# A change to a kernel

A Trainium2 kernel in raw Bass. Each change is traced through the code before it is run; then its result is given, and at the end why.

## The inputs

From the reference program:

~~~python
D_MODEL = 1024
BATCH = 1
SEQ = 256
DEPTH = 4
N_MIXERS = 3
N_A_LAYERS = (DEPTH + 2) // 3
N_B_LAYERS = (DEPTH + 1) // 3
N_C_LAYERS = DEPTH // 3
RMS_EPS = 1e-6
A_EXPAND = 128
A_HEADS = D_MODEL // A_EXPAND
A_HEAD_V = D_MODEL // A_HEADS
A_CHUNK = 64
B_HEAD_DIM = 128
B_HEADS = D_MODEL // B_HEAD_DIM
B_BLOCK = 256
B_TOPK = 3
B_QUERY_BLOCK = 128
REL_BUCKETS = 32
REL_MAX_DISTANCE = 1024
C_WINDOWS = (2, 4, 8, 16)
C_GROUPS = len(C_WINDOWS)
C_GROUP_DIM = D_MODEL // C_GROUPS
D_FF = 4 * D_MODEL
kernel_name = "hybrid_hgrn2_moba_pool_decoder"
_drawn_inputs = setup_inputs
def setup_inputs(seed: int = 0) -> dict:
    key = jax.random.key(seed)
    ks = jax.random.split(key, 16)
    def nrm(k, shape, fan_in):
        return jax.random.normal(k, shape, jnp.float32) * (fan_in ** -0.5)
    def gain(k, shape, s=0.05):
        return 1.0 + s * jax.random.normal(k, shape, jnp.float32)
    return {
        'x': jax.random.normal(ks[0], (BATCH, SEQ, D_MODEL), jnp.float32),
        'norm_mix': gain(ks[1], (DEPTH, D_MODEL)),
        'norm_mlp': gain(ks[2], (DEPTH, D_MODEL)),
        'norm_final': gain(ks[3], (D_MODEL,)),
        'a_w_in': nrm(ks[4], (N_A_LAYERS, D_MODEL, 4 * D_MODEL), D_MODEL),
        'a_lower_bound': jax.random.normal(ks[5], (N_A_LAYERS, A_HEADS * A_EXPAND), jnp.float32),
        'a_head_norm': gain(ks[6], (N_A_LAYERS, A_HEAD_V)),
        'a_w_out': nrm(ks[7], (N_A_LAYERS, D_MODEL, D_MODEL), D_MODEL),
        'b_w_qkv': nrm(ks[8], (N_B_LAYERS, D_MODEL, 3 * D_MODEL), D_MODEL),
        'b_w_out': nrm(ks[9], (N_B_LAYERS, D_MODEL, D_MODEL), D_MODEL),
        'rel_bias': 0.3 * jax.random.normal(ks[10], (REL_BUCKETS, B_HEADS), jnp.float32),
        'c_w_group': nrm(ks[11], (N_C_LAYERS, C_GROUPS, C_GROUP_DIM, C_GROUP_DIM), C_GROUP_DIM),
        'c_scale': gain(ks[12], (N_C_LAYERS, D_MODEL), 0.1),
        'mlp_w1': nrm(ks[13], (DEPTH, D_MODEL, D_FF), D_MODEL),
        'mlp_w2': nrm(ks[14], (DEPTH, D_FF, D_MODEL), D_FF),
    }
def setup_inputs(seed=0):
    import zlib
    import numpy as np
    out = dict(_drawn_inputs(seed))
    spreads = {}
    factors = {'a_lower_bound': 3.053}
    for name, (base, spread) in spreads.items():
        noise = np.random.default_rng([zlib.crc32(name.encode()), seed]).standard_normal(out[name].shape)
        drawn = base * np.exp(spread * noise) if base else spread * noise
        out[name] = __import__('jax').numpy.asarray(drawn.astype(out[name].dtype))
    for name, factor in factors.items():
        out[name] = (out[name] * factor).astype(out[name].dtype)
    return out
~~~

## The kernel

This version passes the check below. Parts that the changes do not touch are left out, as marked.

~~~python
from contextlib import ExitStack
import numpy as np
import concourse.bass as bass
from concourse import mybir
P = 128
ALU = mybir.AluOpType
ACT = mybir.ActivationFunctionType
AX = mybir.AxisListType
F32 = mybir.dt.float32
F32R = mybir.dt.float32r
U8 = mybir.dt.uint8
SEQ, D, DFF, DEPTH, HEADS, BUCKETS = 256, 1024, 4096, 4, 8, 32
KT = D // P
TT = SEQ // P
CH = 512
NCH = DFF // CH
# ... lines 17 to 60 left out
class Chain:
    def __init__(self, eng, sem):
        self.eng, self.own, self.counts, self.last = eng, sem, {}, None
    def did(self, ins, sem=None, value=None):
        key = "own" if sem is None else sem.name
        self.counts[key] = self.counts.get(key, 0) + 1 if value is None else value
        ins.then_inc(self.own if sem is None else sem, 1)
        self.last = (self.own if sem is None else sem, self.counts[key])
    def settle(self):
        if self.last:
            self.eng.wait_ge(*self.last)
def build_decoder(nc, x, norm_mix, norm_mlp, norm_final, a_w_in, a_lower_bound, a_head_norm, a_w_out,
# ... lines 73 to 81 left out
    for layer in range(DEPTH):
# ... lines 83 to 96 left out
    for layer in range(DEPTH):
# ... lines 98 to 104 left out
    with ctx:
        def sb(name, shape, dt=F32):
            return ctx.enter_context(nc.sbuf_tensor(name, shape, dt))
        def sem(name):
            return ctx.enter_context(nc.semaphore(name))
        raw = sb("raw", [P, 2, 2, 2048])
        whi = sb("whi", [P, 2, 2, 2048], F32R)
        wlo = sb("wlo", [P, 2, 2, 2048], F32R)
        xT = sb("xT", [P, KT, SEQ])
        hn = sb("hn", [P, KT, SEQ])
# ... lines 115 to 117 left out
        ident = sb("ident", [P, P])
        ones = sb("ones", [P, P])
# ... lines 120 to 125 left out
        tab = sb("tab", [BUCKETS + 1, HEADS])
# ... lines 127 to 130 left out
        def carve(at, *dims):
            n = int(np.prod(dims))
            v = arena[:, at:at + n]
            names = "abc"[:len(dims)]
            if len(dims) == 1:
                return v
            return v.rearrange(f"p ({' '.join(names)}) -> p {' '.join(names)}", **dict(zip(names[1:], dims[1:])))
        oh = arena_r[:, 0:2048].rearrange("p (a b) -> p a b", a=HEADS)
        ol = arena_r[:, 2048:4096].rearrange("p (a b) -> p a b", a=HEADS)
        scaled = carve(2048, 2, 512)
        act_u = carve(0, 2, 512)
        act_s = carve(1024, 2, 512)
        hh = arena_r[:, 0:2048].rearrange("p (a b c) -> p a b c", a=2, b=4)
        hl = arena_r[:, 2048:4096].rearrange("p (a b c) -> p a b c", a=2, b=4)
        kT = carve(0, HEADS, SEQ)
        qT = carve(2048, HEADS, SEQ)
        v = carve(4096, TT, D)
        lfh = arena_r[:, 0:2048].rearrange("p (a b) -> p a b", a=2)
        lfl = arena_r[:, 2048:4096].rearrange("p (a b) -> p a b", a=2)
        decay_in = carve(6144, 16 * P)
        masks_in = carve(8192, 10, P)
        def by_quad(at):
            return carve(at, 2 * TT * 4 * P).rearrange("p (q t h x) -> p q t h x", q=2, t=TT, h=4)
        kq, qq = by_quad(0), by_quad(2048)
        scratch = [(carve(6144 + 1024 * s, 512), carve(6656 + 1024 * s, 512)) for s in range(2)]
        hn_flat = hn[:, :, :].rearrange("p a b -> p (a b)")
        E = [hn_flat, carve(6144, 2048)]
        pair_ops = [(carve(8192 + 1024 * s, 512), carve(8704 + 1024 * s, 512)) for s in range(2)]
        C0, C1 = carve(10240, D), carve(11264, D)
        att = carve(10240, 4, 3, P)
        cmb = carve(11776, 4, P)
        gate_s = carve(12288, 512)
        gz = [carve(at, 512) for at in (0, 512, 2048, 2560)]
        def halves(flat, at, m, swap):
            if swap:
                at, step = at + 512, m - 512
            else:
                step = m + 512
            return bass.AP(tensor=flat.tensor, offset=flat.offset + at,
                           ap=[list(flat.ap[0]), [2 * m, 256 // m], [step, 2], [1, m]])
        bias = carve(6144, HEADS, SEQ)
        bh = arena_r[:, 0:2048].rearrange("p (a b) -> p a b", a=HEADS)
        bl = arena_r[:, 2048:4096].rearrange("p (a b) -> p a b", a=HEADS)
        probs = carve(8192, 2, 3 * P)
        pT = carve(9216, HEADS, 3 * P)
        flip_in = carve(12416, P)
        bias_row = arena[0:HEADS, 12288:12800]
        gain_rows = arena[0:82, 12288:12288 + P]
        bucket = arena[0:BUCKETS + 1, 4096:4608]
# ... lines 180 to 185 stand in the diff
        lb_a = carve(6144, D)
        hb_pair = ctx.enter_context(nc.psum_tensor("hb", [P, 2, 512], F32))
        hb = [hb_pair[:, i, :] for i in range(2)]
        acc = [ctx.enter_context(nc.psum_tensor(f"acc{i}", [P, 512], F32)) for i in range(4)]
        misc_pair = ctx.enter_context(nc.psum_tensor("misc", [P, 2, 512], F32))
        misc = [misc_pair[:, i, :] for i in range(2)]
        bias_dram = nc.dram_tensor("bias_rows", [HEADS, 2 * SEQ], F32, kind="Internal").ap()
# ... lines 193 to 199 stand in the diff
        low_sb, summed, scaled_done, hh_done, hl_done = (sem("low_sb"), sem("summed"), sem("scaled_done"), sem("hh_done"),
                                                         sem("hl_done"))
        act_chain, dve_chain, pool_chain = sem("act_chain"), sem("dve_chain"), sem("pool_chain")
        const_in, lb_loaded, tab_in, inv_in, x_in, decay_loaded = (sem("const_in"), sem("lb_loaded"), sem("tab_in"), sem("inv_in"), sem("x_in"),
                                    sem("decay_loaded"))
        pool_const, gains_T, gains_sb = sem("pool_const"), sem("gains_T"), sem("gains_sb")
        xT_mm = sem("xT_mm")
        decay_ready = sem("decay_ready")
        gate_act, gate_dve = sem("gate_act"), sem("gate_dve")
        k_tok, kT_mm, kT_sb = sem("k_tok"), sem("kT_mm"), sem("kT_sb")
        lf_ready = sem("lf_ready")
        e_mm, ex_done, p_done, g_mm, g_read, cross_sb = (sem("e_mm"), sem("ex_done"), sem("p_done"),
                                                         sem("g_mm"), sem("g_read"), sem("cross_sb"))
        diag_mm, diag_read, part_done, att_zero = sem("diag_mm"), sem("diag_read"), sem("part_done"), sem("att_zero")
        o_mm, osq_done, oms_mm, ors_done, on_done, oh_done, ol_done = (
            sem("o_mm"), sem("osq_done"), sem("oms_mm"), sem("ors_done"), sem("on_done"), sem("oh_done"),
            sem("ol_done"))
        bias_row_mm, bias_row_sb, bias_out, bias_in, bh_done, bl_done = (
            sem("bias_row_mm"), sem("bias_row_sb"), sem("bias_out"), sem("bias_in"), sem("bh_done"), sem("bl_done"))
        s_mm, smax, sexp, sscaled, p_mm, p_sb = (sem("s_mm"), sem("smax"), sem("sexp"), sem("sscaled"),
                                                 sem("p_mm"), sem("p_sb"))
        silu_done = sem("silu_done")
        band_loaded, yh_done, yl_done, pool_mm = sem("band_loaded"), sem("yh_done"), sem("yl_done"), sem("pool_mm")
        out_mm, out_sb, out_dma = sem("out_mm"), sem("out_sb"), sem("out_dma")
        block = ctx.enter_context(nc.Block())
        def w_k(t, g, kt, lo, hi):
            return t[:, g % 2, kt // 4, kt % 4 * CH + lo:kt % 4 * CH + hi]
        def w_b(t, g, kt, f):
            return t[:, g % 2, kt // 2, kt % 2 * D + f * P:kt % 2 * D + (f + 1) * P]
        def mix_norm(layer):
            return 2 * layer
        def gain_col(n, f):
            if n == 2 * DEPTH:
# ... lines 233 to 236 left out
        def used(g):
            for layer in range(DEPTH):
                for name in ("in", "out", "mlp"):
                    at = first_group.get(f"{name}{layer}")
                    if at is None or g < at:
                        continue
                    k, b = g - at, first_bank[f"{name}{layer}"]
# ... lines 244 to 247 left out
                    elif k == 2 * NCH - 1:
                        found = acc_ready, 4 * (layer + 1), 0
                    elif k > 1 and k % 2 == 0:
                        found = down_done, (NCH - 1) * layer + k // 2, 2
                    else:
                        found = bank_ready, b + 2 * (k if k < 2 else (k + 1) // 2) + 2, 4
            return found
        def o_count(layer):
            return {0: 0, 1: 4, 3: 8}[layer]
        o_banks = [misc[0], misc[1], acc[2], acc[3]]
        ms_banks = [acc[0], acc[1], acc[0], acc[1]]
# ... lines 259 to 264 stand in the diff
            quad, at = divmod(level, 8)
            if at == 7:
                eng.wait_ge(cross_sb, 2 * j + quad + 1)
            else:
                eng.wait_ge(g_read, 14 * j + 7 * quad + at + 1)
        @block.sync
        def _(sp):
# ... lines 272 to 277 left out
            def load(g, src=None):
                for u in range(2):
                    if g >= 2:
                        sp.wait_ge(lo_done, 2 * (g - 2) + u + 1)
# ... lines 282 to 287 left out
            def w2_src(layer, j):
                return [mlp_w2[layer, j * CH + u * 256:j * CH + (u + 1) * 256, :].rearrange("(k p) n -> p k n", p=P)
                        for u in range(2)]
            for layer in range(DEPTH):
                for g in range(first_group[f"in{layer}"], first_group[f"mlp{layer}"]):
# ... lines 293 to 299 left out
                    if layer == 1 and g == first_group["in1"] + 2:
                        sp.wait_ge(bias_out, 16)
                        sp.dma_start(bias, bass.AP(tensor=bias_dram.tensor, offset=0,
                                                   ap=[[1, P], [2 * SEQ, HEADS], [1, SEQ]])).then_inc(bias_in, 16)
# ... lines 304 to 307 left out
                if layer == 2:
                    sp.wait_ge(x_ready, 4 * (2 * layer + 2))
                    sp.dma_start(lb_in, a_lower_bound.rearrange("(a l) d -> a l d", a=1).to_broadcast([P, 2, D]))\
                        .then_inc(lb_loaded, 16)
                with sp.Fori(0, (NCH - 2) // 2) as it:
                    for c in range(4):
                        g = g0 + 3 + c
                        for u in range(2):
                            j = 2 * it + (2 + c // 2 if c % 2 == 0 else 1 + c // 2)
                            if c % 2 == 0:
                                s = mlp_w1[layer, u * 512:(u + 1) * 512, bass.ds(j * CH, CH)]
                            else:
                                s = mlp_w2[layer, bass.ds(j * CH + u * 256, 256), :]
                            s = s.rearrange("(k p) n -> p k n", p=P)
                            sp.wait_ge(lo_done, 8 * it + (2 * (g - 2) + u + 1))
                            sp.dma_start(raw[:, g % 2, u, :].rearrange("p (k n) -> p k n", n=s.shape[2]), s)\
                                .then_inc(raw_in[g % 2][u], 16)
                load(g0 + 2 * NCH - 1, w2_src(layer, NCH - 1))
                if layer == 0:
                    sp.wait_ge(hl_done, 2 * NCH)
                    sp.dma_start(bucket, c_bucket).then_inc(tab_in, 16)
                    sp.dma_start(tab[0:BUCKETS, :], rel_bias).then_inc(tab_in, 16)
                if layer == 1:
                    sp.wait_ge(hl_done, 2 * NCH * 2)
                    sp.dma_start(inv, c_inv.rearrange("(a g) t -> a g t", a=1).to_broadcast([P, 4, SEQ]))\
                        .then_inc(inv_in, 16)
            for t in range(TT):
                sp.wait_ge(out_sb, 2 * (t + 1))
                sp.dma_start(out[0, t * P:(t + 1) * P, :], x_tok[:, t, :]).then_inc(out_dma, 16)
            sp.wait_ge(out_dma, 16 * TT)
        @block.tensor
        def _(pe):
            def ones_mm(n):
                pe.wait_ge(sum_ready, n + 1)
                if n:
                    pe.wait_ge(rstd_ready, n)
                for i in range(2):
                    mm = pe.matmul(ms_bank(n)[:, 0:SEQ], ones[:, :], hn[:, i, :], start=i == 0, stop=i == 1)
# ... lines 346 to 353 stand in the diff
            def norm_steps(n, then=lambda: None):
# ... lines 355 to 360 stand in the diff
                        token_column(n)
                    then()
                return step
            seen = set()
            def need_weights(g, u):
                pe.wait_ge(lo_done, 2 * g + u + 1)
# ... lines 367 to 370 left out
            def mixer_banks(layer, first=0):
                def wait(k):
                    if k >= first + 2:
                        pe.wait_ge(bank_free, free_count(layer) + k - first - 1)
                return wait
            def t_block(g, bank, half, fcol, need, k0=0, k1=KT, x_=(xh, xl)):
                o = bank[:, half * SEQ:(half + 1) * SEQ]
                for kt in range(k0, k1):
# ... lines 379 to 381 left out
                    h, l = (w_k(t, g, kt, fcol * P, (fcol + 1) * P) for t in (whi, wlo))
                    pe.matmul(o, h, x_[0][:, kt, :], start=kt == 0 and half == 0, stop=False,
                              skip_group_check=True)
                    pe.matmul(o, h, x_[1][:, kt, :], start=False, stop=False, skip_group_check=True)
                    mm = pe.matmul(o, l, x_[0][:, kt, :], start=False, stop=kt == KT - 1,
                                   skip_group_check=True)
                return mm
            def w_half(g, bank, t, k0, k1, need):
                for kt in range(k0, k1):
# ... lines 391 to 393 left out
                    h, l = (w_k(x_, g, kt, 0, CH) for x_ in (whi, wlo))
# ... lines 395 to 397 left out
                    mm = pe.matmul(bank[:, :], ls, h, start=False, stop=kt == KT - 1)
                return mm
            def group(kind, g, k, last_read, need, between=lambda: None, banks=hb, x_=(xh, xl),
# ... lines 401 to 415 left out
                for i in range(2):
                    last_read(k + i)
                    for q in range(2):
                        if kind == "T":
                            mm = t_block(g, banks[i], q, 2 * i + q, need, 0, KT, x_)
# ... lines 421 to 425 left out
            def mlp_up(layer, g, lo_at, r_at=None):
                def tile(f, k0, k1):
                    o = out_banks[f]
                    for kt in range(k0, k1):
                        need_x(2 * layer + 1, kt)
                        if f == 0 and kt % 4 == 0:
                            pe.wait_ge(lo_done, lo_at + (kt // 4 + 1))
                        h, l = (w_k(t, g, kt, f * P, (f + 1) * P) for t in (whi, wlo))
                        pe.matmul(o[:, :], h, xhl[:, kt, :, :], start=kt == 0, stop=False, skip_group_check=True)
                        mm = pe.matmul(o[:, 0:SEQ], l, xh[:, kt, :], start=False, stop=kt == KT - 1,
                                       skip_group_check=True)
                    return mm
                if r_at is None:
                    for half in range(2):
                        for f in range(4):
                            if half == 0:
                                pe.wait_ge(x_ready, 4 * (2 * layer + 1) + 1 + f)
                            mm = tile(f, 4 * half, 4 * half + 4)
                            if half and f % 2:
                                mm.then_inc(bank_ready, 1)
                    return
                for i in range(2):
                    pe.wait_ge(summed, r_at + (i - 1))
                    for q in range(2):
# ... lines 450 to 471 stand in the diff
            pe.wait_ge(x_in, 16)
            for f in range(KT):
                for t in range(TT):
                    mm = pe.transpose(acc[f // 2][:, (f % 2 * TT + t) * P:(f % 2 * TT + t + 1) * P],
                                      x_tok[:, t, f * P:(f + 1) * P], ident[:, :])
                if f % 2:
                    mm.then_inc(xT_mm, 1)
            def outputs(weights, p):
                for i in range(2):
                    h = 2 * p + i
                    vt = [v[:, t, h * P:(h + 1) * P] for t in range(TT)]
# ... lines 483 to 487 left out
            for layer in range(DEPTH):
                n = mix_norm(layer)
                g0, b0 = first_group[f"in{layer}"], first_bank[f"in{layer}"]
                need = lambda kt, n=n: need_x(n, kt)
                j = layer // 3
# ... lines 493 to 499 stand in the diff
                        pe.wait_ge(k_tok, 4 * j + 2 * (c // 2) + 2)
                        if c < 2:
                            pe.wait_ge(col_ready, n // 2 + 1)
                        if c >= 2:
                            pe.wait_ge(kT_sb, 4 * j + c - 1)
                        for h in range(2):
                            for t in range(TT):
                                mm = pe.transpose(misc[c % 2][:, (h * TT + t) * P:(h * TT + t + 1) * P],
                                                  v[:, t, (2 * c + h) * P:(2 * c + h + 1) * P], ident[:, :])
                        mm.then_inc(kT_mm, 1)
                    def e_step(i):
# ... lines 511 to 518 left out
                        for k in range(2):
                            h = 4 * (u // 4) + 2 * pair + k
                            o = acc[i % 2][:, k * 256:(k + 1) * 256]
# ... lines 522 to 524 left out
                    def level_product(level):
                        if level >= 2:
                            wait_level_taken(pe, j, level - 2)
                        gb = acc[2 + level % 2]
# ... lines 529 to 534 left out
                    def diagonal_products(quad):
# ... lines 536 to 539 left out
                        for tile in range(TT):
                            gb = acc[tile] if quad else misc[tile]
# ... lines 542 to 545 left out
                    def quad_outputs(quad):
# ... lines 547 to 549 left out
                        for p in (2 * quad, 2 * quad + 1):
                            for i in range(2):
# ... lines 552 to 555 left out
                                mm = pe.matmul(o[:, P:SEQ], v1, att[:, h % 4, 2, :], start=False, stop=True,
                                               skip_group_check=True)
# ... lines 558 to 571 left out
                    def q_steps(quarters=[0]):
                        quarters[0] += 1
                        if quarters[0] == 2:
                            first = 2 if layer == 0 else 0
# ... lines 576 to 603 left out
                    def out_half(k, half):
                        for q in range(2):
                            f = 2 * k + q
                            mm = t_block(go + f // 4, out_banks[k], q, f % 4, need_out, 4 * half, 4 * half + 4, (oh, ol))
# ... lines 608 to 617 left out
                    out_half(1, 0)
                    out_half(2, 0)
                    out_half(3, 0)
                    for k in range(4):
                        out_half(k, 1).then_inc(bank_ready, 1)
# ... lines 623 to 629 stand in the diff
                        if h == 0:
                            pe.wait_ge(bl_done, 1)
                        if h >= 2:
                            pe.wait_ge(sexp, 2 * (h - 1))
                        pe.matmul(s[:, 0:P], flip[:, :], bh[:, h, P:SEQ], start=True, stop=False)
# ... lines 635 to 637 left out
                        pe.matmul(s[:, P:2 * P], ident_r[:, :], bh[:, h, 0:P], start=True, stop=False,
                                  skip_group_check=True)
                        pe.matmul(s[:, P:2 * P], ident_r[:, :], bl[:, h, 0:P], start=False, stop=False,
                                  skip_group_check=True)
                        pe.matmul(s[:, 2 * P:3 * P], ident_r[:, :], bh[:, h, own], start=False, stop=False,
                                  skip_group_check=True)
                        pe.matmul(s[:, 2 * P:3 * P], ident_r[:, :], bl[:, h, own], start=False, stop=False,
                                  skip_group_check=True)
                        mm = pe.matmul(s[:, P:3 * P], qT[:, h, P:SEQ], kT[:, h, :], start=False, stop=True,
                                       skip_group_check=True)
                        mm.then_inc(s_mm, 1)
                    def p_step(h):
# ... lines 650 to 652 left out
                        for q in range(3):
                            mm = pe.transpose(acc[2 + h % 2][:, q * P:(q + 1) * P], probs[:, h % 2, q * P:(q + 1) * P],
                                              ident[:, :])
                        mm.then_inc(p_mm, 1)
                    quarter = [0]
                    def some_steps():
                        h, odd = divmod(quarter[0], 2)
                        if not odd and 0 <= h - 4 < HEADS:
                            s_step(h - 4)
                        if odd and 0 <= h - 5 < HEADS:
                            p_step(h - 5)
# ... lines 664 to 670 stand in the diff
                        group("TTTTWW"[c], g0 + c, 2 * c, bank_wait, need,
                              some_steps if c else norm_steps(n, some_steps), hb if c else acc[0:2], early=c == 0)
                    while quarter[0] < 2 * (HEADS + 5):
                        some_steps()
                    pe.wait_ge(p_sb, HEADS)
# ... lines 676 to 678 left out
                if layer % 3 == 1:
# ... lines 680 to 685 left out
                            need_o(kt)
                    for c in range(2):
                        group("T", go + c, 2 * c, lambda k: None, need_o_once, banks=out_banks[2 * c:2 * c + 2],
                              x_=(oh, ol))
                elif layer % 3 == 2:
# ... lines 691 to 697 stand in the diff
                                for kt in range(2):
                                    f = 2 * (2 * c + i) + kt
                                    need(f)
                                    at = (2 * i + kt) * SEQ
                                    h, l = (w[:, g0 % 2, c, at:at + SEQ] for w in (whi, wlo))
# ... lines 703 to 709 left out
                    for k in range(4):
                        pe.wait_ge(yl_done, 2 * (k // 2) + 2)
                        for i in range(2):
                            f = 2 * k + i
                            o = out_banks[k][:, i * SEQ:(i + 1) * SEQ]
                            for t in range(TT):
                                for y in (yh, yl):
                                    at = 1024 + k % 2 * 512 + t * SEQ
                                    mm = pe.matmul(o, y[:, t, f * P:(f + 1) * P],
                                                   whi[:, g0 % 2, k // 2, at:at + SEQ],
                                                   start=t == 0 and y is yh, stop=t == 1 and y is yl)
                        mm.then_inc(pool_mm, 1)
                g, b = first_group[f"mlp{layer}"], first_bank[f"mlp{layer}"]
                hl0 = 2 * NCH * layer
                mlp_up(layer, g, 2 * g)
                ones_mm(n + 1)
                mlp_up(layer, g + 1, 2 * (g + 1), hl0 + 2)
                mlp_down(layer, g + 2, 0, 2 * (g + 2), hl0, first=True)
                with pe.Fori(0, (NCH - 2) // 2) as it:
                    for c in range(2):
                        mlp_up(layer, g + 3 + 2 * c, 8 * it + 2 * (g + 3 + 2 * c), 4 * it + (hl0 + 4 + 2 * c))
# ... lines 731 to 742 stand in the diff
                    for f in range(4 * c, 4 * c + 4):
                        pe.wait_ge(hn_done, 2 * t + c + 1)
                        mm = pe.transpose(acc[2 * t + c][:, f % 4 * P:(f % 4 + 1) * P],
                                          hn[:, f, t * P:(t + 1) * P], ident[:, :])
                    mm.then_inc(out_mm, 1)
        @block.scalar
        def _(act):
# ... lines 750 to 752 left out
            def split_unit(g, u, it=None, n=2048):
                loads = 16 * (g // 2 + 1)
                act.wait_ge(raw_in[g % 2][u], loads if it is None else 32 * it + loads)
                if g >= 2:
                    signal, at, step = used(g - 2)
                    act.wait_ge(signal, at if it is None else step * it + at)
                act.activation(whi[:, g % 2, u, 0:n], raw[:, g % 2, u, 0:n], ACT.Copy).then_inc(hi_done, 1)
# ... lines 760 to 762 left out
            def take_x(n, between={}):
                for f in range(KT):
                    act.wait_ge(x_ready, 4 * n + f // 2 + 1)
                    if n < 2 * DEPTH:
                        if f == 0 and n == 0:
                            act.wait_ge(gains_sb, 1)
                        act.activation(xh[:, f, :], xT[:, f, :], ACT.Copy, scale=gains[:, gain_col(n, f):gain_col(n, f) + 1])\
                            .then_inc(xh_done, 1)
                    if f in between:
                        between[f]()
                    if f % 4 == 3:
                        fs = slice(f - 3, f + 1)
                        act.activation(hn[:, fs, :], xT[:, fs, :], ACT.Square).then_inc(sq_ready, 1)
            def rms(n):
# ... lines 777 to 779 left out
                ch.did(act.activation(rstd[:, :], ms_bank(n)[:, 0:SEQ], ACT.Ln, scale=1.0 / D, bias=eps_col[:, :]))
                ch.settle()
                act.activation(rstd[:, :], rstd[:, :], ACT.Exp, scale=-0.5).then_inc(rstd_ready, 1)
            take_x(0, {3: lambda: split_unit(0, 0), 5: lambda: split_unit(0, 1)})
# ... lines 784 to 799 left out
            for layer in range(DEPTH):
# ... lines 801 to 807 left out
                if layer % 3 == 0:
# ... lines 809 to 899 left out
                    def o_hi(p):
                        act.wait_ge(on_done, 4 * j + p + 1)
                        act.activation(oh[:, 2 * p:2 * p + 2, :], gz[p].rearrange("p (a b) -> p a b", a=2),
                                       ACT.Copy).then_inc(oh_done, 1)
# ... lines 904 to 963 left out
                elif layer % 3 == 1:
# ... lines 965 to 973 left out
                    def pt_copy(h):
                        act.wait_ge(p_mm, h + 1)
                        act.activation(pT[:, h, :], acc[2 + h % 2][:, 0:3 * P], ACT.Copy).then_inc(p_sb, 1)
                    for k in range(12):
                        if k > 1:
                            split_unit(g0 + 1 + k // 2, k % 2)
                        if k == 2:
                            act.wait_ge(bias_in, 16)
                            act.activation(bh, bias, ACT.Copy).then_inc(bh_done, 1)
# ... lines 983 to 993 left out
                else:
                    act.wait_ge(col_ready, n // 2 + 1)
                    for c in range(2):
                        for t in range(TT):
                            act.wait_ge(bank_ready, b0 + 2 * c + t + 1)
                            act.activation(yh[:, t, c * CH:(c + 1) * CH], acc[2 * c + t][:, :], ACT.Copy,
                                           scale=rcol[:, t:t + 1]).then_inc(yh_done, 1)
                g = first_group[f"mlp{layer}"]
                take_x(n + 1, {} if layer % 3 == 2 else {1: lambda: split_unit(g, 0), 5: lambda: split_unit(g, 1)})
                g, b = first_group[f"mlp{layer}"], first_bank[f"mlp{layer}"]
                r0 = 2 * NCH * layer
                def hidden(par, b_at, r_at, down_at=None, first=False):
                    for i in range(2):
                        act.wait_ge(bank_ready, b_at + (i + 1))
                        if not first:
                            act.wait_ge(hh_done, r_at + (i - 1))
                        act.activation(act_u[:, i, :].rearrange("p (a b) -> p a b", a=2), up_pairs[i][:, :, SEQ:2 * SEQ],
                                       ACT.Copy).then_inc(low_sb, 1)
                        if first and i == 0:
                            rms(n + 1)
                        act.wait_ge(scaled_done, r_at + (i + 1))
                        if not first:
                            act.wait_ge(hl_done, r_at + (i - 1))
                        act.activation(act_s[:, i, :], act_u[:, i, :], ACT.Square)
                        if down_at is not None:
                            act.wait_ge(down_done, down_at)
                        act.activation(hh[:, par, 2 * i:2 * i + 2, :],
# ... lines 1021 to 1023 left out
                hidden(0, b, r0, first=True)
# ... lines 1025 to 1027 left out
                with act.Fori(0, (NCH - 2) // 2) as it:
                    for c in range(2):
                        split(g + 4 + 2 * c, it)
                        hidden(c, 4 * it + (b + 4 + 2 * c), 4 * it + (r0 + 4 + 2 * c),
                               2 * it + ((NCH - 1) * layer + 1 + c))
                        split(g + 5 + 2 * c, it)
                if layer == 2:
                    after_dve()
                    turn(act.activation(lb_in, carve(10240, 2, D), ACT.Exp))
                if g + 2 * NCH < n_groups:
                    if layer == 1:
                        act.wait_ge(band_loaded, 16)
                    split(g + 2 * NCH)
# ... lines 1041 to 1047 stand in the diff
            ch = Chain(dve, dve_chain)
            def split_unit(g, u, it=None, n=2048):
                at = 2 * g + u + 1
                dve.wait_ge(hi_done, at if it is None else 8 * it + at)
                dve.tensor_tensor(wlo[:, g % 2, u, 0:n], raw[:, g % 2, u, 0:n],
                                  whi[:, g % 2, u, 0:n].bitcast(F32), ALU.subtract).then_inc(lo_done, 1)
# ... lines 1054 to 1056 left out
            def take_x(n, update, between={}):
                def lo(f):
                    dve.wait_ge(xh_done, 8 * n + f + 1)
                    ch.did(dve.scalar_tensor_tensor(out=xl[:, f, :], in0=xT[:, f, :],
                                                    scalar=gains[:, gain_col(n, f):gain_col(n, f) + 1],
                                                    in1=xh[:, f, :].bitcast(F32), op0=ALU.mult, op1=ALU.subtract),
# ... lines 1063 to 1076 stand in the diff
                ch.settle()
            dve.wait_ge(pool_const, 6)
            dve.wait_ge(gains_T, 1)
            ch.did(dve.tensor_copy(gains[:, :], misc[1][:, 0:82]), gains_sb)
            ch.settle()
            def start(k):
                dve.wait_ge(xT_mm, k + 1)
                z = acc[k][:, :].rearrange("p (a b) -> p a b", a=2)
                ch.did(dve.tensor_copy(xT[:, 2 * k:2 * k + 2, 0:P], z[:, :, 0:P]))
                ch.did(dve.tensor_copy(xT[:, 2 * k:2 * k + 2, P:SEQ], z[:, :, SEQ - 1:P - 1:-1]), x_ready)
# ... lines 1087 to 1089 left out
            take_x(0, lambda k: None, {2: lambda: split_unit(0, 0), 3: lambda: split_unit(0, 1)})
# ... lines 1091 to 1100 left out
            for layer in range(DEPTH):
                n = mix_norm(layer)
# ... lines 1103 to 1111 left out
                if layer % 3 == 0:
                    def gate_a(c, t):
                        cs = slice(c * CH, (c + 1) * CH)
# ... lines 1115 to 1216 left out
                    def operands(level):
                        quad, lev = divmod(level, 8)
                        e, at = E[level // 2 % 2], 1024 * (level % 2)
# ... lines 1220 to 1313 left out
                    gate_silu_b(3)
                    o_norm(2)
                    o_norm(3)
                    split_unit(out0 + 1, 1)
                    o_lo(2)
# ... lines 1319 to 1325 stand in the diff
                        if h >= 2:
                            dve.wait_ge(sexp, 2 * (h - 1))
                            ch.settle()
                        ch.did(dve.tensor_reduce(small[:, k:k + 1], acc[h % 2][:, 0:P], AX.X, ALU.max))
                        ch.did(dve.tensor_reduce(small[:, k + 1:k + 2], acc[h % 2][:, P:3 * P], AX.X, ALU.max))
# ... lines 1331 to 1342 left out
                    def empty(k):
# ... lines 1344 to 1347 left out
                        z = (hb if c else acc)[i][:, :].rearrange("p (a b) -> p a b", a=2)
                        if c >= 4:
                            ins = dve.tensor_scalar(v[:, i, (c - 4) * CH:(c - 3) * CH], hb[i][:, :],
# ... lines 1351 to 1412 left out
                def hidden(par, r_at, first=False):
                    for i in range(2):
# ... lines 1415 to 1418 left out
                        if first and i == 0:
# ... lines 1420 to 1426 left out
                        dve.tensor_tensor(hl[:, par, 2 * i:2 * i + 2, :],
                                          act_s[:, i, :].rearrange("p (a b) -> p a b", a=2),
                                          hh[:, par, 2 * i:2 * i + 2, :].bitcast(F32), ALU.subtract).then_inc(hl_done, 1)
                split(g + 1)
                hidden(0, r0, first=True)
# ... lines 1432 to 1441 left out
                with dve.Fori(0, (NCH - 2) // 2) as it:
# ... lines 1443 to 1449 left out
                if g + 2 * NCH < n_groups:
                    split(g + 2 * NCH)
                if layer == 2:
                    after_act()
                    ch.settle()
# ... lines 1455 to 1462 stand in the diff
                    for f in (2 * k, 2 * k + 1):
                        col = gain_col(2 * DEPTH, f)
                        ch.did(dve.tensor_scalar(x_gained[:, f, :], xT[:, f, :], gains[:, col:col + 1], None, ALU.mult))
                take_x(n + 2, mlp_out, {k: lambda k=k: gained(k) for k in range(4)} if layer == DEPTH - 1 else {})
            dve.wait_ge(rstd_ready, 2 * DEPTH + 1)
            ch.settle()
            for t, own in ((0, slice(0, P)), (1, slice(SEQ - 1, P - 1, -1))):
                for c in range(2):
                    fs = slice(4 * c, 4 * c + 4)
                    r = rstd[:, own].rearrange("p (a b) -> p a b", a=1).to_broadcast([P, 4, P])
                    ch.did(dve.tensor_tensor(hn[:, fs, t * P:(t + 1) * P], x_gained[:, fs, own], r, ALU.mult), hn_done)
            for t in range(TT):
                for c in range(2):
                    dve.wait_ge(out_mm, 2 * t + c + 1)
                    ch.did(dve.tensor_copy(x_tok[:, t, c * CH:(c + 1) * CH], acc[2 * t + c][:, :]), out_sb)
        @block.gpsimd
        def _(pool):
            ch = Chain(pool, pool_chain)
            ch.did(pool.memset(ident[:, :], 0.0))
# ... lines 1482 to 1484 left out
            ch.did(pool.affine_select(out=ident[:, :], in_=ident[:, :], compare_op=ALU.not_equal, fill=1.0, base=0,
                                      pattern=[[-1, P]], channel_multiplier=1), pool_const)
            ch.settle()
            ch.did(pool.memset(ones[:, :], 1.0), pool_const)
# ... lines 1489 to 1491 left out
            ch.did(pool.memset(tab[BUCKETS:BUCKETS + 1, :], MASKED), pool_const)
# ... lines 1493 to 1497 left out
            ch.did(pool.tensor_copy(ident_r[:, :], ident[:, :]), pool_const)
# ... lines 1499 to 1510 left out
            for layer in range(DEPTH):
# ... lines 1512 to 1516 left out
                if layer == 1:
                    pool.wait_ge(bias_row_sb, 1)
                    pool.dma_start(bias_dram, bias_row).then_inc(bias_out, 16)
# ... lines 1520 to 1542 left out
~~~

## The check

Each version is built for the chip and then run in the instruction-level simulator with its race detector on. The run must end, and the outputs must be finite and agree with the reference within bounds. A version can fail by a data race, a semaphore race, a deadlock, NaN or inf, wrong values, a read of memory that it has not written, or a refusal by the build. The simulator fills memory that was never written with NaN and refuses most reads of bytes that still belong to an earlier tile. The race detector takes semaphore waits and drains, with what follows from them, as order. Queue order serves between TensorE's matmuls and transposes, except in the row-tile case below; on another engine it does not order a compute instruction's write after an earlier compute instruction's read, whatever the distance. It also counts as data races, when nothing orders them, two engines on one PSUM bank and 32-partition quadrant, reads included; two matmuls from different row tiles of one tiling mode into one bank and quadrant; and two Pool instructions in which different Q7 cores both read or both write the same 16 partitions, the cores being counted from each operand's start partition. A wait on an engine's compute instruction covers its earlier compute instructions. Most reads of SBUF or PSUM bytes last written under another tensor's name are refused, padding included.

## Change 1, to the kernel above

~~~diff
--- before.py
+++ after.py
@@ -180,6 +180,7 @@
         yh, yl = (w.rearrange("p (t a) b -> p t (a b)", t=TT) for w in (oh, ol))
         inv = carve(4096, 4, SEQ)
         x_tok = carve(0, TT, D)
+        y_tok = carve(0, 4, CH)
         x_gained = carve(4096, KT, SEQ)
         o_r_at = [hn_flat[:, 512 * p:512 * p + 512] for p in range(4)]
         lb_in = carve(4096, 2, D)
@@ -193,7 +194,7 @@
         raw_in = [[sem(f"raw_in{p}{u}") for u in range(2)] for p in range(2)]
         hi_done, lo_done, down_done = sem("hi_done"), sem("lo_done"), sem("down_done")
         bank_ready, bank_free = sem("bank_ready"), sem("bank_free")
-        acc_ready = sem("acc_ready")
+        acc_ready, y_sb, back_mm = sem("acc_ready"), sem("y_sb"), sem("back_mm")
         x_ready, sq_ready, sum_ready, ms_mm = sem("x_ready"), sem("sq_ready"), sem("sum_ready"), sem("ms_mm")
         rstd_ready, hn_done = sem("rstd_ready"), sem("hn_done")
         xh_done, xl_done, col_mm, col_ready = sem("xh_done"), sem("xl_done"), sem("col_mm"), sem("col_ready")
@@ -259,6 +260,8 @@
         out_banks = [hb[0], hb[1], misc[0], misc[1]]
         up_pairs = [hb_pair, misc_pair]
         def ms_bank(n):
+            if n == 2 * DEPTH:
+                return hb[0]
             return acc[3] if n % 2 else misc[0]
         after_quarter = [(0,), (1,), (2, 3), (4,), (5,), (6, 7), (8,), (9,), (10, 11), (12,), (13,), (14, 15), (), (), (), ()]
         def wait_level_taken(eng, j, level):
@@ -346,8 +349,6 @@
                 mm.then_inc(ms_mm, 1)
             def token_column(n):
                 pe.wait_ge(rstd_ready, n + 1)
-                if n == mix_norm(1):
-                    pe.wait_ge(bias_row_sb, 1)
                 for t in range(TT):
                     mm = pe.transpose(misc[1][:, t * P:(t + 1) * P], rstd[:, t * P:(t + 1) * P], ident[:, :])
                 mm.then_inc(col_mm, 1)
@@ -355,6 +356,8 @@
                 at = [0]
                 def step():
                     at[0] += 1
+                    if at[0] == 1 and n:
+                        back_transposes(n // 2 - 1, 1)
                     if at[0] == 3:
                         ones_mm(n)
                     if at[0] == 4:
@@ -450,22 +453,34 @@
                         mm = tile(2 * i + q, 0, KT)
                     mm.then_inc(bank_ready, 1)
             def mlp_down(layer, g, par, lo_at, hl_at, first=False, last=False):
-                for f in range(KT):
-                    o = acc[f // 2][:, f % 2 * SEQ:(f % 2 + 1) * SEQ]
-                    for kt in range(4):
-                        if f == 0 and kt % 2 == 0:
-                            pe.wait_ge(lo_done, lo_at + (kt // 2 + 1))
-                            pe.wait_ge(hl_done, hl_at + (kt // 2 + 1))
-                        h, l = (w_b(t, g, kt, f) for t in (whi, wlo))
-                        st = first and kt == 0 and f % 2 == 0
-                        pe.matmul(o, h, hh[:, par, kt, :], start=st, stop=False, skip_group_check=True)
-                        pe.matmul(o, h, hl[:, par, kt, :], start=False, stop=False, skip_group_check=True)
-                        mm = pe.matmul(o, l, hh[:, par, kt, :], start=False, stop=last and kt == 3,
-                                       skip_group_check=True)
-                    if last and f % 2:
-                        mm.then_inc(acc_ready, 1)
-                    if not last and f == KT - 1:
-                        mm.then_inc(down_done, 1)
+                for c in range(2):
+                    for t in range(TT):
+                        o = acc[2 * c + t][:, :]
+                        for kt in range(4):
+                            if c == 0 and t == 0 and kt % 2 == 0:
+                                pe.wait_ge(lo_done, lo_at + (kt // 2 + 1))
+                                pe.wait_ge(hl_done, hl_at + (kt // 2 + 1))
+                            at = kt % 2 * D + c * CH
+                            h, l = (w[:, g % 2, kt // 2, at:at + CH] for w in (whi, wlo))
+                            ys, yl = (y[:, par, kt, t * P:(t + 1) * P] for y in (hh, hl))
+                            pe.matmul(o, ys, h, start=first and kt == 0, stop=False, skip_group_check=True)
+                            pe.matmul(o, ys, l, start=False, stop=False, skip_group_check=True)
+                            mm = pe.matmul(o, yl, h, start=False, stop=last and kt == 3, skip_group_check=True)
+                        if last:
+                            mm.then_inc(acc_ready, 1)
+                            if c == 1 and t == 0:
+                                back_transposes(layer, 0)
+                if not last:
+                    mm.then_inc(down_done, 1)
+            def back_transposes(layer, c):
+                pe.wait_ge(y_sb, 4 * layer + 2 * c + 2)
+                for k in (2 * c, 2 * c + 1):
+                    for f in (2 * k, 2 * k + 1):
+                        for t in range(TT):
+                            at = (f % 2 * TT + t) * P
+                            mm = pe.transpose(out_banks[k][:, at:at + P], y_tok[:, 2 * c + t, f % 4 * P:(f % 4 + 1) * P],
+                                              ident[:, :])
+                    mm.then_inc(back_mm, 1)
             pe.wait_ge(pool_const, 2)
             pe.wait_ge(const_in, 16 * 5)
             pe.transpose(misc[1][:, 0:82], gain_rows, ident[0:82, 0:82]).then_inc(gains_T, 1)
@@ -493,7 +508,10 @@
                 if layer % 3 == 0:
                     free = mixer_banks(layer, 4)
                     def acc_read(k):
-                        pe.wait_ge(x_ready, 4 * n + k + 1)
+                        if layer:
+                            pe.wait_ge(y_sb, 4 * (layer - 1) + k + 1)
+                        else:
+                            pe.wait_ge(x_ready, 4 * n + k + 1)
                     group("W", g0, 0, acc_read, need, norm_steps(n), acc[0:2], early=True)
                     group("W", g0 + 1, 2, lambda k: None, need, banks=acc[2:4])
                     def k_transposes(c):
@@ -623,7 +641,8 @@
                 elif layer % 3 == 1:
                     pe.wait_ge(tab_in, 32)
                     pe.wait_ge(pool_const, 6)
-                    pe.matmul(misc[1][0:HEADS, :], tab[:, :], bucket, start=True, stop=True).then_inc(bias_row_mm, 1)
+                    pe.wait_ge(y_sb, 4 * (layer - 1) + 3)
+                    pe.matmul(acc[2][0:HEADS, :], tab[:, :], bucket, start=True, stop=True).then_inc(bias_row_mm, 1)
                     def s_step(h):
                         s = acc[h % 2]
                         pe.wait_ge(bank_free, free_count(layer) + 4 * (h // 4 + 1))
@@ -664,7 +683,7 @@
                         quarter[0] += 1
                     def bank_wait(k):
                         if k < 2:
-                            pe.wait_ge(x_ready, 4 * n + k + 1)
+                            pe.wait_ge(y_sb, 4 * (layer - 1) + k + 1)
                         elif k >= 4:
                             pe.wait_ge(bank_free, free_count(layer) + k - 1)
                     for c in range(6):
@@ -691,7 +710,9 @@
                     for c in range(2):
                         for t in range(TT):
                             if c == 0:
-                                pe.wait_ge(x_ready, 4 * n + t + 1)
+                                pe.wait_ge(y_sb, 4 * (layer - 1) + t + 1)
+                                if t == 1:
+                                    back_transposes(layer - 1, 1)
                             for i in range(2):
                                 o = acc[2 * c + t][:, i * SEQ:(i + 1) * SEQ]
                                 need_weights(g0, c)
@@ -731,12 +752,14 @@
                         mlp_down(layer, g + 4 + 2 * c, (1 + c) % 2, 8 * it + 2 * (g + 4 + 2 * c),
                                  4 * it + (hl0 + 2 * (1 + c)))
                 mlp_down(layer, g + 2 * NCH - 1, 1, 2 * (g + 2 * NCH - 1), hl0 + 2 * NCH - 2, last=True)
+                if layer == DEPTH - 1:
+                    back_transposes(layer, 1)
             n = 2 * DEPTH
             for f in range(KT):
                 pe.wait_ge(sq_ready, 2 * n + f // 4 + 1)
                 if f == 0:
                     pe.wait_ge(rstd_ready, n)
-                mm = pe.matmul(misc[0][:, 0:SEQ], ones[:, :], hn[:, f, :], start=f == 0, stop=f == KT - 1)
+                mm = pe.matmul(hb[0][:, 0:SEQ], ones[:, :], hn[:, f, :], start=f == 0, stop=f == KT - 1)
             mm.then_inc(ms_mm, 1)
             for t in range(TT):
                 for c in range(2):
@@ -1041,7 +1064,14 @@
                 if layer == 2:
                     after_dve()
                     turn(act.activation(lb_a, lb_a, ACT.Ln))
-                take_x(n + 2)
+                def y_copy(i):
+                    act.wait_ge(acc_ready, 4 * layer + i + 1)
+                    if i == 0:
+                        act.wait_ge(hl_done, 2 * NCH * (layer + 1))
+                    act.activation(y_tok[:, i, :], acc[i][:, :], ACT.Copy).then_inc(y_sb, 1)
+                for i in range(3):
+                    y_copy(i)
+                take_x(n + 2, {1: lambda: y_copy(3)})
             rms(2 * DEPTH)
         @block.vector
         def _(dve):
@@ -1063,14 +1093,11 @@
                            xl_done)
                 for k in range(4):
                     update(k)
-                    if n < 2 * DEPTH and k:
-                        lo(2 * k - 2)
-                        lo(2 * k - 1)
+                    if n < 2 * DEPTH and k % 2:
+                        for f in range(2 * k - 2, 2 * k + 2):
+                            lo(f)
                     if k in between:
                         between[k]()
-                if n < 2 * DEPTH:
-                    lo(6)
-                    lo(7)
             def column(n):
                 dve.wait_ge(col_mm, n // 2 + 1)
                 ch.did(dve.tensor_copy(rcol[:, :], misc[1][:, 0:SEQ:P]), col_ready)
@@ -1319,7 +1346,7 @@
                     o_lo(3)
                 elif layer % 3 == 1:
                     dve.wait_ge(bias_row_mm, 1)
-                    ch.did(dve.tensor_copy(bias_row, misc[1][0:HEADS, :]), bias_row_sb)
+                    ch.did(dve.tensor_copy(bias_row, acc[2][0:HEADS, :]), bias_row_sb)
                     def row_max(h):
                         dve.wait_ge(s_mm, h + 1)
                         k = 2 * (h % 2)
@@ -1455,8 +1482,8 @@
                     ch.did(dve.tensor_tensor(C0, C0, lb_a, ALU.subtract))
                     turn(dve.tensor_tensor(C1, C1, lb_a, ALU.subtract))
                 def mlp_out(k):
-                    dve.wait_ge(acc_ready, 4 * layer + k + 1)
-                    ch.did(dve.tensor_tensor(xT[:, 2 * k:2 * k + 2, :], acc[k][:, :].rearrange("p (a b) -> p a b", a=2),
+                    dve.wait_ge(back_mm, 4 * layer + k + 1)
+                    ch.did(dve.tensor_tensor(xT[:, 2 * k:2 * k + 2, :], out_banks[k][:, :].rearrange("p (a b) -> p a b", a=2),
                                              xT[:, 2 * k:2 * k + 2, :], ALU.add), x_ready)
                     ch.settle()
                 def gained(k):
~~~

### Trace

1. Hunks in order.
 - `y_tok = carve(0, 4, CH)`: arena columns 0..2047.
 - New semaphores `y_sb` and `back_mm`.
 - `ms_bank(2*DEPTH)` becomes `hb[0]`.
 - `token_column` drops its `bias_row_sb` wait.
 - `norm_steps` calls `back_transposes(n // 2 - 1, 1)` at its first step.
 - `mlp_down` becomes token-major into `acc[2c+t]`. New `back_transposes` writes `out_banks`.
 - First-bank waits in layers 1 to 3 move to `y_sb`.
 - The bias-row product moves from `misc[1]` to `acc[2]`.
 - Layer 2 transposes at c=0, t=1. The last layer transposes after its MLP, and the final ones product goes to `hb[0]`.
 - ACT gains `y_copy`. DVE regroups `lo`, reads the bias row from `acc[2]`, and `mlp_out` reads `out_banks`.

2. Shapes in `mlp_down`. `hh[:, par, kt, t*P:(t+1)*P]` is K=128 by 128 tokens and stationary. The weight slice starts at `kt % 2 * D + c * CH`: kt=0,c=0 gives 0..511, and kt=3,c=1 gives 1536..2047 in unit 1. That is the layout of `w_b`. Output is 128 by 512 fp32, one whole bank. The three products match the old ones (hi·hi, hi·lo, lo·hi). The local `yl` hides only the outer name inside this function.

3. Accumulation. Each bank gets one `start` at chunk 0, kt=0, covering all 512 columns, and no second start until the next MLP. The Trainium skill's PSUM page says `first_mm` clears the bank over the written quadrants. The single group per bank loses nothing.

4. Values after the transposes. For k=3 (c=1), f=6,7 read `y_tok[:, 2+t, 256..511]` and write columns `(f % 2 * TT + t) * P`. `mlp_out` views the bank as (a=2, b=256), so feature tile f gets its 256 columns in the same order as `xT`. The reversed second half stays reversed, since tokens keep `hh` order.

5. Can `y_tok` trample live bytes? It overlays `act_u` (0..1023) and `act_s` (1024..2047), while `hh` and `hl` lie in `arena_r`. `y_copy(0)` waits `hl_done >= 16*(layer+1)`: two per chunk, eight chunks. The last `hl_done` is the DVE read of `act_s`; its input `hh` comes from ACT after the Square that read `act_u`. So the overlay is free, and that wait covers ACT's own earlier reads as well.

6. PE/ACT cycle, layer 0. The last `mlp_down` increments `acc_ready` to 1, 2, then 3 after c=1,t=0, before `back_transposes(0,0)` waits `y_sb >= 2`. ACT copies 0 and 1 need `acc_ready` 1 and 2. PE then emits `back_mm` 1 and 2 and runs c=1,t=1 to give `acc_ready` 4. ACT copies 2, enters `take_x`, needs `x_ready` from `back_mm` 1, and after f=1 copies 3. Nothing returns to an unissued event. For layer 3 the thresholds are `y_sb` 14 and 16, with four copies per layer.

7. Does the first half of x reach PE before the second transpose? `update(0)` and `update(1)` need only `back_mm` 1 and 2. DVE now issues `lo(0)`..`lo(3)` after k=1, before `update(2)` waits `back_mm` 3. They need `xh_done` for f=3, reached from `x_ready` 2. The former order would have held `lo(2)` behind `update(2)`; the regrouping removes that.

8. Where does step one fall in an early group? The `group` body for `early` is left out. If a full kt 0..7 pass preceded it, PE would need `x_ready` 3 before producing `back_mm` 3. The `early` name and the existing step count point to half passes, but the printed lines do not settle it. In layer 2 the printed loop is explicit: c=0,t=0 needs f=0..3, then the transpose precedes any f=4..7. Whether hidden lines there call `norm_steps` is likewise not visible.

9. Banks hb and misc. `back_transposes(.,0)` writes hb after `y_sb`, which follows all of `hl_done`, hence the last reads of both up pairs. DVE reads hb at `back_mm` 1,2 and misc at 3,4. `ones_mm(n)` into `misc[0]` waits `sum_ready`, behind the squares of all x and so behind `mlp_out(2)` and `(3)`. `token_column` into `misc[1]` is later still. Closed.

10. Final norm. The loop starts on `sq_ready` 17, which implies only x tiles 0..3. `misc[0]` could then still be under DVE's read, but `hb[0]` was read before `x_ready` 1 of that set. ACT's `rms` picks `hb[0]` by the new `ms_bank`. The later transposes reuse `acc`, whose four copies completed before PE passed `y_sb` 16.

11. Bank acc. Group 0 of layers 1 and 3 waits `y_sb` for acc[0] and acc[1]; acc[2:4] in layer 3 come after the `y_sb` +4 wait in step one. Layer 2's c=1 follows the same wait. Closed.

12. Bias row. PE waits `y_sb >= 3`, so ACT has left acc[2]. DVE's read signals `bias_row_sb`; the Pool store, `bias_out`, reload, `bias_in`, `bh` and `bl_done` follow. `s_step(0)` waits `bl_done`, and the first acc[2] transpose is in `p_step(0)`, later on PE. `misc[1]` no longer holds the row, so the wait removed from `token_column` guarded nothing more.

13. `lo(2k)` now follows `update(k)` directly. Could the DVE read be unordered after its write? `xh_done` for that f follows ACT's `x_ready` wait, so completion is carried back. `start(k)` has two writes under one `x_ready`, and a wait covers earlier ones.

14. Weight slots. `down_done` rises once after both c and t loops, seven per layer; `acc_ready` reaches `4*(layer+1)` at the very last product. So `used` still marks finished reads. `y_tok` readers in the next layer precede rstd, on which the evacuations into low arena columns should rest; those lines are mostly hidden.

15. Every printed suspicion closes. The riskiest access is the `y_tok` write over `act_u` and `act_s`, closed by `act.wait_ge(hl_done, 2 * NCH * (layer + 1))`. The remaining exposure is a hang through the unseen order in `group`. The forecast is a pass.

Verdict before the run: it passes the check (chance of passing: 80 in 100).

### Result

The version passed the check. It also gave the right result on a Trainium2 chip.

## Why change 1 passed

A near version failed with a data race:

~~~text
PsumBankConflict: PSUM bank conflict (core 0): PE WRITE(misc) and the earlier DVE READ(misc) both use PSUM bank 6, partitions 0-31, and nothing orders them: the earlier instruction is DVE instruction #795 and engine PE is only synchronized with DVE instructions through #792.
Prior Instruction I-9453 : DVE TensorTensor wait:S[back_mm]>=15 out=[dt.float32@xT_set+1024:[[2048, 128], [1, 512]]] in=[dt.float32@misc_set:[[1024, 128], [1, 512]], dt.float32@xT_set+1024:[[2048, 128], [1, 512]]] op=AluOpType.add  update:S[x_ready]++1
[cut]
~~~

From that version to this one:

~~~diff
--- before.py
+++ after.py
@@ -261,4 +261,6 @@
         up_pairs = [hb_pair, misc_pair]
         def ms_bank(n):
+            if n == 2 * DEPTH:
+                return hb[0]
             return acc[3] if n % 2 else misc[0]
         after_quarter = [(0,), (1,), (2, 3), (4,), (5,), (6, 7), (8,), (9,), (10, 11), (12,), (13,), (14, 15), (), (), (), ()]
@@ -348,6 +350,4 @@
             def token_column(n):
                 pe.wait_ge(rstd_ready, n + 1)
-                if n == mix_norm(1):
-                    pe.wait_ge(bias_row_sb, 1)
                 for t in range(TT):
                     mm = pe.transpose(misc[1][:, t * P:(t + 1) * P], rstd[:, t * P:(t + 1) * P], ident[:, :])
@@ -642,5 +642,6 @@
                     pe.wait_ge(tab_in, 32)
                     pe.wait_ge(pool_const, 6)
-                    pe.matmul(misc[1][0:HEADS, :], tab[:, :], bucket, start=True, stop=True).then_inc(bias_row_mm, 1)
+                    pe.wait_ge(y_sb, 4 * (layer - 1) + 3)
+                    pe.matmul(acc[2][0:HEADS, :], tab[:, :], bucket, start=True, stop=True).then_inc(bias_row_mm, 1)
                     def s_step(h):
                         s = acc[h % 2]
@@ -759,5 +760,5 @@
                 if f == 0:
                     pe.wait_ge(rstd_ready, n)
-                mm = pe.matmul(misc[0][:, 0:SEQ], ones[:, :], hn[:, f, :], start=f == 0, stop=f == KT - 1)
+                mm = pe.matmul(hb[0][:, 0:SEQ], ones[:, :], hn[:, f, :], start=f == 0, stop=f == KT - 1)
             mm.then_inc(ms_mm, 1)
             for t in range(TT):
@@ -1346,5 +1347,5 @@
                 elif layer % 3 == 1:
                     dve.wait_ge(bias_row_mm, 1)
-                    ch.did(dve.tensor_copy(bias_row, misc[1][0:HEADS, :]), bias_row_sb)
+                    ch.did(dve.tensor_copy(bias_row, acc[2][0:HEADS, :]), bias_row_sb)
                     def row_max(h):
                         dve.wait_ge(s_mm, h + 1)
~~~

The place most easily broken is the final norm, where the ones product starts on half of x. Its first wait is `pe.wait_ge(sq_ready, 2 * n + f // 4 + 1)`, which is 17 for n = 8. ACT's Square behind that count needs `x_ready` 33 and 34 only, so it orders PE after `mlp_out(0)` and `mlp_out(1)`, the readers of hb[0] and hb[1].

The near version wrote `misc[0][:, 0:SEQ]` there. `mlp_out(2)` reads that bank after `back_mm` 4·3+2+1 = 15, exactly the wait in the message. The message names misc, bank 6, and says PE is synchronized with DVE only through #792, short of #795. #792 is likely the add or an instruction close to `mlp_out(1)`; the message does not name it.

In this version `mm = pe.matmul(hb[0][:, 0:SEQ], ...)` writes a bank whose last DVE read precedes `x_ready` 33. `return hb[0]` in `ms_bank` makes `rms(2 * DEPTH)` read the same bank. The message and the PSUM page give the rule: two engines on one bank and quadrant need an order. Per the result, the chip output was also right; that run belongs to this version, and no chip run of the near version is shown.

The trace in hindsight. The forecast was right. Step 10 decided it: it found that `sq_ready` 17 covers only x tiles 0..3, leaving misc[0] open, and closed hb[0] by the earlier read.

Step 3 is false in "no second start until the next MLP": the layer 1 mixer writes `acc[2][0:HEADS, :]` and `s[:, 0:P]` in acc[0] and acc[1] with start=True; what holds is one start per bank among the down products of an MLP (`ones_mm(n + 1)` also starts in acc[3], before the first `mlp_down`). Step 13 is false in "`lo(2k)` now follows `update(k)` directly": after `update(1)` come lo(0), lo(1), then lo(2). Neither changes the outcome.

Step 8 left the order inside `group` open, and steps 9, 11 and 14 lean on left-out lines; the pass settles the hang doubt of step 8.

To carry over. When transposed results are moved into PSUM banks that a following reduction also writes, compare the reduction's first wait with the last reader of that exact bank: a wait that covers half of the tiles frees only the banks of that half.
